# A change to a kernel

A Trainium2 kernel in raw Bass. Each change is traced through the code before it is run; then its result is given, and at the end why.

## The inputs

From the reference program:

~~~python
D_MODEL = 2048
BATCH = 1
SEQ = 256
DEPTH = 1
GRID_W = 64
GM_GROUPS = 8
GM_HEAD = 128
GM_WIDTH = GM_GROUPS * GM_HEAD
CHUNK = 128
NA_HEADS = 16
NA_HEAD_DIM = 64
NA_WIDTH = NA_HEADS * NA_HEAD_DIM
NA_KR = 8
NA_KC = 16
N_BRANCH = 2
IN_COLS = 2 * GM_WIDTH + 3 * NA_WIDTH + N_BRANCH * D_MODEL
D_FF = 5504
CONV_W = 3
RMS_EPS = 1e-6
LN_EPS = 1e-5
NEG_INF = -1e30
DEPTH_2 = 2
CHUNK_2 = 64
N_MIXERS = 2
EPS = 1e-6
A_HEADS = 16
A_HEAD_DIM = 128
A_INNER = A_HEADS * A_HEAD_DIM
CONV_K = 4
B_HEADS = 16
B_HEAD_DIM = 128
B_INNER = B_HEADS * B_HEAD_DIM
LEFT_CHUNKS = 8
BAND = (LEFT_CHUNKS + 1) * CHUNK_2
REL_CLIP = 256
_drawn_inputs = setup_inputs
def setup_inputs(seed=0):
    out = dict(first_inputs(seed))
    for name, value in second_inputs(seed + 1).items():
        if name != "x":
            out[name + "_2"] = value
    return out
def setup_inputs(seed=0):
    import zlib
    import numpy as np
    out = dict(_drawn_inputs(seed))
    spreads = {}
    factors = {'gm_ln_b': 8.0,
     'conv_b': 6.715,
     'norm_w_2': 3.142,
     'a_out_norm_w_2': 5.311,
     'b_q_norm_w_2': 8.0,
     'b_k_norm_w_2': 8.0}
    for name, (base, spread) in spreads.items():
        noise = np.random.default_rng([zlib.crc32(name.encode()), seed]).standard_normal(out[name].shape)
        drawn = base * np.exp(spread * noise) if base else spread * noise
        out[name] = __import__('jax').numpy.asarray(drawn.astype(out[name].dtype))
    for name, factor in factors.items():
        out[name] = (out[name] * factor).astype(out[name].dtype)
    return out
~~~

## The kernel

This version passes the check below. Parts that the changes do not touch are left out, as marked.

~~~python
from contextlib import ExitStack
import concourse.bass as bass
from concourse import mybir
F32 = mybir.dt.float32
F32R = mybir.dt.float32r
U16 = mybir.dt.uint16
ACT = mybir.ActivationFunctionType
ALU = mybir.AluOpType
AX_X = mybir.AxisListType.X
P = 128
T = 256
TB = T // P
D = 2048
KD = D // P
GMW = 1024
# ... lines 16 to 18 left out
NKR, NKC, GRID = 8, 16, 64
# ... lines 20 to 24 left out
C = 64
# ... lines 26 to 31 left out
FOUR = [4] * 4
# ... lines 33 to 36 left out
def stream_plan():
# ... lines 38 to 43 left out
    for _ in range(2):
# ... lines 45 to 51 left out
    for t, loads, act, k0, width, begins, ends_ in parts:
        k, n = 0, sum(loads)
        for load in loads:
            first = (load + 1) // 2
# ... lines 56 to 68 left out
T_A = T_DOWN2 + 4
T_B = T_A + 20
N_TILES = T_B + 20
# ... lines 72 to 80 stand in the diff
    return i - 8
def band_turn(gi, kind):
    if kind == "q" and gi == 0:
        return BAND_TURNS
    if kind == "q":
        return BAND_TURNS + 5 * (gi - 1) + 4
    return BAND_TURNS + 5 * gi + {"k": 1, "p0": 2, "p1": 3, "y": 5}[kind]
# ... lines 88 to 101 left out
def program(nc, ins, out, parts=4):
    last_tile = {1: T_UP1, 2: T_A, 3: T_B, 4: N_TILES}[parts]
    last_half = TILE_END[last_tile - 1]
    with ExitStack() as ctx:
        sems = {}
        def S(name):
            if name not in sems:
                sems[name] = ctx.enter_context(nc.semaphore(name))
            return sems[name]
# ... lines 111 to 155 left out
        z_stage = Region(y_at + nbytes([P, 12, T])).put("z_stage", [P, HG, T])
        late_planes = Region(y_at + nbytes([P, KD + 12, T])).put("late_planes", [P, TB, 2, 512], U16)
        G = [[ctx.enter_context(nc.psum_tensor(f"gemm{a}{tb}", [P, 512], F32)) for tb in range(TB)] for a in range(2)]
        AX = [ctx.enter_context(nc.psum_tensor(f"aux{i}", [P, 512], F32)) for i in range(4)]
# ... lines 160 to 182 left out
        early = Region(r.at - 3 * nbytes([P, GMW]))
# ... lines 184 to 205 left out
        tok = r.put("tok", [P, TB, 512])
# ... lines 207 to 268 left out
        bva = r.put("bva", [P, TB, 512])
# ... lines 270 to 277 left out
        W = dict(zip(("in", "branch", "out", "up", "down", "a_in", "a_out", "b_in", "b_out"),
# ... lines 279 to 281 left out
        planes = r.put("row_planes", [P, TB, 2, 512], U16)
# ... lines 283 to 287 left out
        SKEW, BAND = 7 * P, 2 * P + C
        na_skew = nc.dram_tensor("na_bias_copies", (NAH, GRID, SKEW), F32, kind="Internal").ap()
# ... lines 290 to 292 left out
        band_skew = nc.dram_tensor("band_bias_copies", (H, C, BAND), F32, kind="Internal").ap()
# ... lines 294 to 297 left out
        def _(sp):
            count = [0]
            def tile(name, loads, col, k0=0, turn=0, halves=0, width=512, between=None, before=None, ready=None, behind=None):
                k = k0
                for j, n in enumerate([size for load in loads for size in ((load + 1) // 2, load // 2)]):
                    if before and j in before:
                        before[j]()
                    if between and k == 2:
                        sp.wait_ge(S("x_landed0"), 16)
                    if between and k > 2:
                        between(k // 2)
                    m = count[0]
                    slot = m % RAW
                    if halves:
                        sp.wait_ge(S("gains_landed"), 16 * 4)
                    if m >= RAW:
                        sp.wait_ge(S("lo_done"), turn * halves + (m - RAW + 1))
                    src = W[name][k * P:(k + n) * P, :]
                    if name == "up":
                        src = src.rearrange("(k p) (two f) -> p k two f", p=P, two=2)[:, :, :, bass.ds(col, width // 2)]
                        if ready and j in ready:
                            ready[j]()
                        for two in range(2):
                            sp.dma_start(raw[:, slot, 0:n, two * (width // 2):(two + 1) * (width // 2)],
                                         src[:, :, two, :]).then_inc(S(f"w_landed{slot}"), 16)
                    else:
                        src = src.rearrange("(k p) n -> p k n", p=P)[:, :, bass.ds(col, width)]
                        if ready and j in ready:
                            ready[j]()
                        sp.dma_start(raw[:, slot, 0:n, 0:width], src).then_inc(S(f"w_landed{slot}"), 16)
                    if behind and j in behind:
                        behind[j]()
                    count[0] += 1
                    k += n
            def loop(turns, halves, per_turn):
                before = count[0]
# ... lines 334 to 337 left out
            def keep_planes(src, i, slot, event="planes_written"):
                sp.wait_ge(S("planes"), i + 1)
                sp.dma_start(row_planes[slot].rearrange("(t p) w c -> p t (w c)", p=P),
                             src[:, :, :, :].rearrange("p t w c -> p t (w c)")).then_inc(S(event), 16)
            def kept(i):
                sp.wait_ge(S("planes_written"), written(i) * 16 + 16)
            def turn_planes(dst, slot, event="planes_turned"):
                sp.dma_start_transpose(dst[:, :, :].bitcast(U16),
                                       row_planes[slot].rearrange("t w c -> (t w) c")).then_inc(S(event), 16)
# ... lines 347 to 352 left out
            def load_bias(u, j):
# ... lines 354 to 357 left out
                src = bass.AP(tensor=na_skew.tensor, offset=(2 * u + h) * GRID * SKEW + (1 - a) * P + GRID - 1,
# ... lines 359 to 371 left out
            def na_turn(at):
# ... lines 373 to 383 left out
                if at == 14:
                    return dict(before={0: lambda: p_keep(1)}, ready={0: lambda: na_wait(even, 3)}, behind={0: lambda: p_spread(0)})
                if at == 16:
                    return dict(before={0: lambda: keep_planes(na_planes[2], NA_TURNS["q1"], 0, rows)},
                                ready={1: lambda: na_wait(odd, 1)}, behind={1: lambda: p_spread(1)})
                if at == 20:
                    return dict(before={0: lambda: p_keep(2)}, ready={0: lambda: na_wait(rows, 1)}, behind={0: lambda: turn_planes(qT, 0)})
                if at == 22:
                    return dict(before={1: lambda: p_keep(3)}, ready={1: lambda: na_wait(even, 4)}, behind={1: lambda: p_spread(2)})
                if at == 24:
                    return dict(before={1: lambda: keep_planes(na_planes[2], NA_TURNS["k1"], 1, rows)})
                if at == 26:
                    return dict(ready={0: lambda: na_wait(odd, 2)}, behind={0: lambda: p_spread(3)})
                if at == 30:
                    return dict(ready={0: lambda: na_wait(rows, 2)}, behind={0: lambda: turn_planes(kT, 1)})
                if at == 38:
                    return dict(before={1: lambda: p_keep(4)})
                if at == 42:
                    return dict(before={0: lambda: p_keep(5)}, ready={0: lambda: na_wait(even, 5)}, behind={0: lambda: p_spread(4)})
                if at == 44:
                    return dict(ready={1: lambda: na_wait(odd, 3)}, behind={1: lambda: p_spread(5)})
# ... lines 405 to 408 left out
                if at == 52:
                    return dict(ready={0: lambda: na_wait(even, 6, 3)}, behind={0: lambda: p_spread(6)})
                if at == 54:
                    return dict(ready={1: lambda: na_wait(odd, 4)}, behind={1: lambda: p_spread(7)})
                return {}
            def x_piece(b):
                cols = slice(b * 256, (b + 1) * 256)
                sp.dma_start(x[:, :, cols], ins["x"][0, :, cols].rearrange("(t p) c -> p t c", p=P)).then_inc(S(f"x_landed{b}"), 16)
            tile("in", FOUR, GMW, between=x_piece)
            for j, v in enumerate((ins["norm_ffn"], ins["norm_w_2"][0], ins["norm_w_2"][1], ins["norm_final_cols"])):
                sp.dma_start(gains[:, 1 + j, :], v).then_inc(S("gains_landed"), 16)
            sp.dma_start(lng[:, :], ins["gm_ln_g"][0].partition_broadcast(P)).then_inc(S("consts_landed"), 16)
            sp.dma_start(lnb[:, :], ins["gm_ln_b"][0].partition_broadcast(P)).then_inc(S("consts_landed"), 16)
            tile("in", [4, 4], GMW + 512)
            sp.dma_start(wsT[:, :, :], ins["gm_w_s"]).then_inc(S("consts_landed"), 16)
            sp.dma_start(bsT[:, :], ins["gm_b_s"]).then_inc(S("consts_landed"), 16)
            tile("in", [4, 4], GMW + 512, 8)
            sp.dma_start(taps[:, 0:3, :], ins["conv_k"]).then_inc(S("consts_landed"), 16)
            sp.dma_start(taps[:, 3, :], ins["conv_b"]).then_inc(S("consts_landed"), 16)
            sp.dma_start(ctap[:, :, :], ins["a_conv_w_2"]).then_inc(S("consts_landed"), 16)
            for j, n in enumerate(("a_out_norm_w_2", "b_q_norm_w_2", "b_k_norm_w_2")):
                sp.dma_start(head_gains[:, j:j + 1], ins[n]).then_inc(S("consts_landed"), 16)
# ... lines 431 to 452 left out
            if parts >= 2:
# ... lines 454 to 456 left out
                tile("up", FOUR, UP1 * 256, width=256)
                loop(UP2 - 1, 8, lambda i, kw: tile("up", FOUR, i * 256 + (UP1 * 256 + P), **kw))
                for i in range(4):
                    tile("down", DOWN2, i * 512, 2 * UP1, **(turn_rows(X_TURNS[2] + i - 1, 8) if i else {}))
            def k_turn(gi):
                return dict(before={2: lambda: keep_planes(planes, band_turn(gi, "k"), 1)},
                            ready={4: lambda: kept(band_turn(gi, "k"))}, behind={4: lambda: turn_planes(bkT, 1)})
            def v_turn(gi):
                def ready():
                    kept(V_TURNS[gi])
                    if gi == 2:
# ... lines 468 to 485 stand in the diff
                keep_planes((planes, y_planes)[pr], band_turn(gi, f"p{pr}"), 3 + pr)
            def p_turn(gi, pr):
                turn_planes(bpT[pr], 3 + pr, f"p_turned{pr}")
            def p_turns(gi):
                return dict(before={1: lambda: p_write(gi, 0), 4: lambda: p_write(gi, 1)},
                            ready={2: lambda: kept(band_turn(gi, "p0")), 6: lambda: kept(band_turn(gi, "p1"))},
                            behind={2: lambda: p_turn(gi, 0), 6: lambda: p_turn(gi, 1)})
            def q_and_y_turn(gi):
                return dict(before={2: lambda: keep_planes(planes, band_turn(gi + 1, "q"), 0),
                                    5: lambda: keep_planes(y_planes, band_turn(gi, "y"), 2)},
                            ready={4: lambda: kept(band_turn(gi + 1, "q")), 7: lambda: kept(band_turn(gi, "y"))},
                            behind={4: lambda: turn_planes(bqT, 0), 7: lambda: turn_planes(y_stage, 2, "y_turned")})
            for name, part in (("a", 3), ("b", 4)):
                if parts >= part:
                    for j in range(3):
                        for k in range(4):
# ... lines 502 to 506 left out
                            if name == "b" and (j, k) == (0, 0):
                                hooks = dict(ready={0: lambda: kept(X_TURNS[3] + 1)}, behind={0: lambda: turn_planes(end_stage[1], 1, "p_turned0")},
                                             before={1: lambda: x_write(2)})
                            if name == "b" and (j, k) == (0, 1):
                                hooks = dict(ready={1: lambda: kept(X_TURNS[3] + 2)}, behind={1: lambda: turn_planes(end_stage[2], 2, "p_turned1")})
                            tile(name + "_in", [4], j * D, 4 * k, **hooks)
                            if name == "b" and (j, k) == (2, 2):
                                turn_planes(bqT, 0)
                            if name == "b" and j:
                                if (j, k) == (1, 0):
                                    sp.wait_ge(S("band_cut"), 1)
                                    sp.wait_ge(S("band_copied"), 16)
                                a, w, h = j - 1, (P + C, 2 * P)[j - 1], k * HG
                                src = bass.AP(tensor=band_skew.tensor, offset=P - a * C + h * C * BAND,
# ... lines 521 to 529 stand in the diff
                                        behind={4: lambda: p_turn(3, 0)}),
                              1024: dict(before={0: lambda: p_write(3, 1)}, ready={2: lambda: kept(band_turn(3, "p1"))},
                                         behind={2: lambda: p_turn(3, 1)})}
                    for k0, loads in ((0, [4, 4, 4]), (12, [4])):
                        for col in (0, 512, 1024):
                            tile(name + "_out", loads, col, k0, **(last_p.get(col, {}) if name == "b" and k0 == 0 else {}))
                    tile(name + "_out", FOUR, 1536,
                         **(dict(before={4: lambda: x_write(0), 7: lambda: x_write(1)}, ready={6: lambda: kept(X_TURNS[3])},
                                 behind={6: lambda: turn_planes(end_stage[0], 0)}) if name == "a" and parts == 4 else {}))
            if parts == 2:
                sp.wait_ge(S("x_normed"), 4)
            for c in range(4):
                for tb in range(TB):
                    if parts == 4 and c == 3:
                        for j in range(2):
                            cols = slice(c * 512 + j * 256, c * 512 + (j + 1) * 256)
                            sp.wait_ge(S("last_sum"), tb * 2 + j + 1)
                            sp.dma_start(out[0, tb * P:(tb + 1) * P, cols], x[:, tb, cols]).then_inc(S("stored"), 16)
                        continue
                    if parts != 2:
                        sp.wait_ge(S(f"read_out{tb}"), last_tile - 3 + c)
                    cols = slice(c * 512, (c + 1) * 512)
                    sp.dma_start(out[0, tb * P:(tb + 1) * P, cols], x[:, tb, cols]).then_inc(S("stored"), 16)
            sp.wait_ge(S("stored"), 16 * (TB * 4 + (TB if parts == 4 else 0)))
# ... lines 554 to 562 left out
        def act_half(act, pl):
# ... lines 564 to 570 left out
            src, hi, _ = slots(m)
            nc.scalar.activation(hi, src, ACT.Copy).then_inc(S("hi_done"), 1)
            pl.m += 1
        def dve_half(dve, pl):
# ... lines 575 to 578 left out
            src, hi, lo = slots(m)
            nc.vector.tensor_tensor(lo, src, hi.bitcast(F32), ALU.subtract).then_inc(S("lo_done"), 1)
# ... lines 581 to 587 left out
        def pe_half(pe, pl):
# ... lines 589 to 600 left out
            _, wh, wl = slots(m)
# ... lines 602 to 618 left out
            order = [(k, tb) for k in range(h["n"]) for tb in range(TB)]
            if t == N_TILES - 1 and h["stop"]:
                order.sort(key=lambda at: at[1])
            for k, tb in () if is_up(t) else order:
# ... lines 623 to 626 left out
                nc.tensor.matmul(dst, xh, wh[:, k, :], start=False, stop=False)
                mm = nc.tensor.matmul(dst, xl, wh[:, k, :], start=False, stop=h["stop"] and k == h["n"] - 1)
                if t == N_TILES - 1 and h["stop"] and (k, tb) == (h["n"] - 1, 0):
# ... lines 630 to 639 stand in the diff
            return f"p_turned{s - 1}" if j == 3 and s else "planes_turned"
        def x_count(j, s):
            return 16 * (1 if j == 3 and s else turned(X_TURNS[j] + s + 1))
# ... lines 643 to 650 left out
        def run(half, halves, *sides):
            for _ in range(halves):
                half()
                for s in sides:
                    next(s, None)
# ... lines 656 to 660 left out
        def _(pool):
# ... lines 662 to 677 left out
            if parts >= 3:
                pool.wait_ge(S("read_out1"), T_UP1)
# ... lines 680 to 719 left out
                def delta(gi):
                    ready, free = pool.to_reg(gi * 3 + 2), pool.to_reg(gi * 4 + (T_A + 3))
                    pool.wait_ge(S("chunk_masks"), 1)
                    pool.wait_ge(S("c_silu"), ready)
# ... lines 724 to 742 left out
        def _(act):
# ... lines 744 to 746 left out
            none = iter(())
# ... lines 748 to 750 left out
            def words_apart(src, dst, i):
                words = src.bitcast(U16).rearrange("p t (c w) -> p t w c", w=2)
                for w in range(2):
                    e = A(dst[:, :, w, :], words[:, :, w, :], ACT.Copy)
                e.then_inc(S("planes"), 1)
# ... lines 756 to 770 left out
            def end_x():
                yield
                yield
                yield
                end_apart(0)
                yield
                yield
                end_apart(1)
                yield
                yield
                end_apart(2)
                yield
                yield
                yield
                for s in range(2):
                    x_hi(3, s, 0)
                    yield
                    x_hi(3, s, 1)
                    yield
# ... lines 790 to 793 left out
            def turn_x(j, s, c=None):
                yield
                if j != 2:
                    x_hi(j, 2, 0)
                    x_hi(j, 2, 1)
                yield
                if c is not None:
                    root(c)
                x_hi(j, s, 0)
                yield
                x_hi(j, s, 1)
                if c != 2:
                    yield
# ... lines 807 to 988 left out
            def up_read(t, n):
# ... lines 990 to 994 left out
                e.then_inc(S("read_out0"), 1)
# ... lines 996 to 1031 left out
            if parts >= 2:
                act.wait_ge(S("read_out1"), T_UP1 - 3)
# ... lines 1034 to 1039 left out
                act.dma_start(wab[:, :, :], W["a_in"][:, 4 * D:].rearrange("(k p) n -> p k n", p=P)).then_inc(S("ab_landed"), 16)
                feed_forward(T_UP2, UP1, UP2, DOWN2, 1)
            def sums_of_squares(src, dst, junk, event=None, after=None, blocks=range(TB)):
# ... lines 1043 to 1045 left out
                for tb in blocks:
                    for h in range(HG):
                        c = slice(h * HD, (h + 1) * HD)
                        e = A(junk[tb][:, c], src[:, tb, c], ACT.Square, accum_out=dst[:, tb, h:h + 1])
                if event:
                    e.then_inc(S(event), 1)
            def conv_side(gi, part):
                n = gi * 3 + part
                buf = xk if part == 1 else xc
# ... lines 1055 to 1067 stand in the diff
                yield
                yield
                act.wait_ge(S("c_conv"), n + 1)
# ... lines 1071 to 1074 left out
                act.wait_ge(S("c_back"), n + 1)
# ... lines 1076 to 1103 left out
            def v_apart(gi):
                yield
                yield
                act.wait_ge(S("read_out1"), T_A + 4 * gi + 3)
                act.wait_ge(S("planes_written"), 16 * written(V_TURNS[gi]))
# ... lines 1109 to 1121 stand in the diff
                yield
            def delta(gi):
                more = gi < 3
                for _ in range(3):
                    yield
                if more:
# ... lines 1128 to 1181 left out
            def read_rows(t, part, bufs, norm, planes_read=0):
                tile_done(act, pl, t)
                if planes_read:
                    act.wait_ge(S("planes"), planes_read)
                if part == 3:
                    for tb in range(TB):
# ... lines 1188 to 1194 stand in the diff
                        finish(first)
                        act.wait_ge(S("rstd_done"), norm + 1)
# ... lines 1197 to 1210 stand in the diff
                read_rows(t0 + 15, 3, bufs, norm)
                run(half, 18, s, g)
                finish(g)
                run(half, 6, out_turned)
                run(half, 8, out_turned)
            def renorm():
                turns = turn_x(2, 3, 2)
                yield from turns
                yield
                for k in range(4):
                    act.wait_ge(S("x_normed"), k + 1)
                    tb, e = k // 2, k % 2
                    cols = slice(e * 1024, (e + 1) * 1024)
                    i = A(x_squares[:, tb, cols], x[:, tb, cols], ACT.Square, accum_out=squares[:, tb, e:e + 1])
                    if k < 3:
                        yield
                i.then_inc(S("x_squared"), 1)
                root(3)
            def decays():
# ... lines 1230 to 1256 left out
                A(edec[:, :, :], edec[:, :, :], ACT.Exp).then_inc(S("decays"), 1)
# ... lines 1258 to 1264 left out
                yield
                act.wait_ge(S("d_arg0"), 1)
                for tb in range(TB):
# ... lines 1268 to 1274 stand in the diff
                n = gi * 2 + part
                if part == 2:
                    return
                i = band_turn(gi, "qk"[part])
                sums_of_squares(tok, bss, [bsq[:, tb, :] for tb in range(TB)], "b_sums", ("read_out1", gi * 4 + (T_B + part + 1)))
# ... lines 1280 to 1285 left out
                act.wait_ge(S("planes_written"), written(i) * 16)
# ... lines 1287 to 1289 left out
            def band(gi):
                for _ in range(5):
                    yield
                act.wait_ge(S("planes_turned"), (turned(BAND_TURNS) + 2 * gi) * 16)
# ... lines 1294 to 1319 left out
                else:
                    words_apart(by[:, :, :], y_planes, band_turn(gi, "y"))
                    for _ in range(8):
                        yield
                    act.wait_ge(S("y_turned"), gi * 16 + 16)
# ... lines 1325 to 1331 stand in the diff
            half = lambda: dve_half(dve, pl)
            V = nc.vector
            none = iter(())
# ... lines 1335 to 1358 left out
            def turn_x(j, s, c=None):
                dve.drain()
                x_pieces(s, 0)
                yield
                x_pieces(s, 1)
                if c is not None:
                    mean_squares(c)
                if j != 2:
                    x_lo(j, 2, 0)
                    x_lo(j, 2, 1)
                yield
                if c is not None:
                    inverse_root(c)
                x_lo(j, s, 0)
                yield
                x_lo(j, s, 1)
                if c != 2:
                    yield
# ... lines 1377 to 1398 left out
            def turn_three(j):
                for step in range(8):
                    s, tb = step // 2, step % 2
                    if s < 3:
                        dve.drain()
                        x_pieces(s, tb)
                    if s >= 2:
                        x_lo(j, s - 2, tb)
                    yield
# ... lines 1408 to 1549 left out
            for n in range(4):
# ... lines 1551 to 1557 left out
                cols = slice(n * 512, (n + 1) * 512)
# ... lines 1559 to 1567 left out
            def add_tile(t, at):
                tile_done(dve, pl, t)
                for tb in range(TB):
                    dst = x[:, tb, bass.ds(at, 512)]
                    src = AX[tb] if t in IN_AUX else G[t % 2][tb]
# ... lines 1573 to 1578 left out
            def up_side(t, blk0, kt, n, width=2):
                w = width
                dve.wait_ge(S("read_out0"), pl.tiles(t + 1))
                for i in range(2 * w):
                    e = V.tensor_tensor(ut[:, i, :], up_banks(t)[i][:, 0:T], ut[:, i, :], ALU.add)
                e.then_inc(S("read_out1"), 1)
# ... lines 1585 to 1644 left out
            def factors(gi):
# ... lines 1646 to 1651 left out
                dve.wait_ge(S("decays"), 1)
# ... lines 1653 to 1659 left out
            def conv_side(gi, part):
                n = gi * 3 + part
                buf = xk if part == 1 else xc
                yield
                for b in range(2):
                    dve.wait_ge(S("c_mid"), n * 2 + b + 1)
# ... lines 1666 to 1672 stand in the diff
                        if tap < 2:
                            dve.drain()
                    if b == 0:
                        yield
                i.then_inc(S("c_conv"), 1)
# ... lines 1678 to 1680 left out
                if part == 2:
                    dve.wait_ge(S("c_back"), n + 1)
# ... lines 1683 to 1714 left out
                sums(view(Zb, 0, [[b * b, BASE // (2 * b)]] * (b < 8) + [[1, b], [b, b]]), b)
            def right_part(b, event=None):
                pair = 2 * b * (BASE + 1)
# ... lines 1718 to 1724 stand in the diff
                V.scalar_tensor_tensor(out=zT_lo[:, at, :], in0=z_stage[:, :, :], scalar=head_gains[:, 0:1],
                                       in1=zT_hi[:, at, :].bitcast(F32), op0=ALU.mult, op1=ALU.subtract).then_inc(S("z_lo"), 1)
                yield
            def delta(gi):
                more = gi < 3
# ... lines 1730 to 1841 left out
                V.tensor_copy(tmp[:, 1, :], AX[3][:, :]).then_inc(S("d_scan_out"), 1)
                yield
                dve.wait_ge(S("d_scan_o_out"), gi * 2 + 2)
# ... lines 1845 to 1851 stand in the diff
                V.tensor_tensor(sso[:, :, :], sso[:, :, :], fac[:, 1, :, :], ALU.mult)
                dve.drain()
                V.tensor_scalar(sso[:, :, :], sso[:, :, :], RMS_EPS, None, ALU.add).then_inc(S("d_o_mean"), 1)
# ... lines 1855 to 1877 left out
            def read_rows(t, part, bufs, norm, planes_read=0):
                if part < 3:
                    tile_done(dve, pl, t)
                    if planes_read:
# ... lines 1882 to 1888 stand in the diff
                        finish(first)
                    read_rows(t0 + part, part, bufs, norm, band_turn(0, "q") + 1 if norm == 4 and part == 1 else 0)
# ... lines 1891 to 1903 stand in the diff
                run(half, 18, g, s)
                finish(g)
                for s in range(3):
                    run(half, 2)
                    add_tile(t0 + 16 + s, s * 512)
                run(half, 8, out_turned)
                if norm == 4:
                    dve.wait_ge(S("first_rows"), 1)
                    for tb in range(TB):
                        if tb:
                            tile_done(dve, pl, t0 + 19)
                        for j in range(2):
                            dst = x[:, tb, 1536 + j * 256:1536 + (j + 1) * 256]
                            V.tensor_tensor(dst, dst, G[(t0 + 19) % 2][tb][:, j * 256:(j + 1) * 256], ALU.add).then_inc(S("last_sum"), 1)
                else:
                    add_tile(t0 + 19, 1536)
            def renorm():
                turns = turn_x(2, 3, 2)
                next(turns)
                dve.wait_ge(S("chunk_masks"), 1)
                V.tensor_reduce(ident4[:, :], ident[:, :].rearrange("p (j c) -> p c j", j=4), AX_X, ALU.add).then_inc(S("ident4"), 1)
                V.tensor_reduce(own[:, :], pick[:, :, :], AX_X, ALU.add)
                V.tensor_reduce(less[:, :], pick[:, :, :], AX_X, ALU.add, negate=True)
                yield
                yield from turns
                dve.wait_ge(S("nf_landed"), 16)
                dve.wait_ge(S("hT_turned"), 8 + 2 + 2)
                for k in range(4):
                    tb, e = k // 2, k % 2
                    cols = slice(e * 1024, (e + 1) * 1024)
                    V.scalar_tensor_tensor(out=x[:, tb, cols], in0=x[:, tb, cols], scalar=rstd[:, 2, tb:tb + 1],
                                           in1=nf[:, cols], op0=ALU.mult, op1=ALU.mult).then_inc(S("x_normed"), 1)
                    yield
                dve.wait_ge(S("x_squared"), 1)
                V.tensor_tensor(rms[:, 3, :], squares[:, :, 0], squares[:, :, 1], ALU.add)
                dve.drain()
                V.tensor_scalar(rms[:, 3, :], rms[:, 3, :], 1.0 / D, RMS_EPS, ALU.mult, ALU.add).then_inc(S("meansq"), 1)
                dve.wait_ge(S("rooted"), 4)
                V.reciprocal(rstd[:, 3, :], rms[:, 3, :])
                dve.drain()
                V.tensor_tensor(rstd[:, 3, :], rstd[:, 3, :], rstd[:, 2, :], ALU.mult).then_inc(S("rstd_done"), 1)
                dve.drain()
            def decays():
# ... lines 1947 to 1981 left out
                dve.drain()
                V.tensor_tensor(edec[:, :, :], gx[:, :, :], AX[3][:, P:P + TB * H].rearrange("p (t h) -> p t h", t=TB),
# ... lines 1984 to 1990 stand in the diff
                n = gi * 2 + part
                if part == 2:
# ... lines 1993 to 2000 left out
                scaled(tok, tok, bss[:, :, :]).then_inc(S("b_normed"), 1)
# ... lines 2002 to 2004 left out
            def band(gi):
# ... lines 2006 to 2051 left out
                dve.wait_ge(S("read_out1"), gi * 4 + T_B + 4)
# ... lines 2053 to 2065 left out
                else:
                    for _ in range(9):
                        yield
                    dve.wait_ge(S("z_hi"), gi + 5)
                    at = bass.ds(gi * HG, HG)
                    V.tensor_tensor(zT_lo[:, at, :], y_stage[:, :, :], zT_hi[:, at, :].bitcast(F32),
# ... lines 2072 to 2078 stand in the diff
            half = lambda: pe_half(pe, pl)
            none = iter(())
            MM, turn = nc.tensor.matmul, nc.tensor.transpose
            def turn_rows(src, banks, event, at=0):
                for i, b in enumerate(banks):
                    for e in range(2):
                        for tb in range(TB):
                            c = (at + 2 * i + e) * P
                            m = turn(AX[b][:, e * T + tb * P:e * T + (tb + 1) * P], src[:, tb, c:c + P], ident[:, :])
# ... lines 2088 to 2093 left out
            def turn_x(j, s, t):
                yield
                pe.wait_ge(S("read_out0"), t + 1)
                pe.wait_ge(S("read_out1"), t + 1)
                x_turned(j, s, 0)
                x_turned(j, s, 1)
                yield
                yield
                yield
# ... lines 2103 to 2143 left out
            def attend():
                def scores(n):
                    if n % 2 == 0:
                        pe.wait_ge(S("planes_turned"), 16 * (2 + n))
# ... lines 2148 to 2161 left out
                def values(n):
                    pe.wait_ge(S("na_max"), 8 if n < 2 else 16)
                    if n == 0 or n == 2:
                        pe.wait_ge(S("read_out0"), 7 + 3 * (n // 2))
                        pe.wait_ge(S("read_out1"), 7 + 3 * (n // 2))
# ... lines 2167 to 2233 left out
            if parts >= 2:
                feed_forward(T_UP1, 0, UP1, DOWN1, 0)
# ... lines 2236 to 2249 stand in the diff
                yield
                yield
                pe.wait_ge(S("c_silu"), n + 1)
# ... lines 2253 to 2255 left out
                m.then_inc(S("c_back"), 1)
# ... lines 2257 to 2260 left out
            def delta(gi):
                def gram(rhs):
                    for tb in range(TB):
                        for h in range(HG):
                            cols = slice(tb * P, (tb + 1) * P)
                            m = MM(AX[tb][:, h * P:(h + 1) * P], xk[:, h, cols], rhs[:, h, cols], start=True, stop=True)
                    m.then_inc(S("d_gram"), 1)
                more = gi < 3
# ... lines 2269 to 2279 left out
                for l in range(2):
                    n, turned = gi * 2 + l + 1, gi * 3 + l + 1
                    pe.wait_ge(S("chunk_masks"), 1)
                    pe.wait_ge(S("d_level"), n)
                    pe.wait_ge(S("d_T"), turned)
# ... lines 2285 to 2298 left out
                n, turned, one = gi * 2 + 2, gi * 3 + 3, gi * 2 + 1
                pe.wait_ge(S("chunk_masks"), 1)
                pe.wait_ge(S("d_T"), turned)
# ... lines 2302 to 2359 left out
            def stack(t0, side, group, z_done, norm, second, out_turned):
                for part in range(3):
                    if part == 0:
                        first_tile("hT_lo_done", 8 * norm, turn_x(norm, 3, t0 - 1))
                    else:
                        run(half, 8, side(0, part - 1), second)
                finish(second)
                for i in range(3):
                    g = group(i)
                    run(half, 8, g)
                    for part in range(3):
                        run(half, 8, side(i + 1, part - 1) if part else side(i, 2), g)
                    finish(g)
                g, s = group(3), side(3, 2)
                run(half, 6, g)
                run(half, 2, s, g)
                run(half, 18, s, g)
                finish(g)
                pe.wait_ge(S("z_lo"), z_done)
                run(half, 6)
                run(half, 8, out_turned)
            def decays():
# ... lines 2382 to 2499 left out
~~~

## The check

Each version is built for the chip and then run in the instruction-level simulator with its race detector on. The run must end, and the outputs must be finite and agree with the reference within bounds. A version can fail by a data race, a semaphore race, a deadlock, NaN or inf, wrong values, a read of memory that it has not written, or a refusal by the build. The simulator fills memory that was never written with NaN and refuses most reads of bytes that still belong to an earlier tile. The race detector takes semaphore waits and drains, with what follows from them, as order. Queue order serves between TensorE's matmuls and transposes, except in the row-tile case below; on another engine it does not order a compute instruction's write after an earlier compute instruction's read, whatever the distance. It also counts as data races, when nothing orders them, two engines on one PSUM bank and 32-partition quadrant, reads included; two matmuls from different row tiles of one tiling mode into one bank and quadrant; and two Pool instructions in which different Q7 cores both read or both write the same 16 partitions, the cores being counted from each operand's start partition. A wait on an engine's compute instruction covers its earlier compute instructions. Most reads of SBUF or PSUM bytes last written under another tensor's name are refused, padding included.

## Change 1, to the kernel above

~~~diff
--- before.py
+++ after.py
@@ -72,9 +72,9 @@
 IN_AUX = (T_A + 18, T_B + 18)
 assert len(TILE_END) == N_TILES
 NA_TURNS = {"q0": 0, "k0": 1, 0: 2, 1: 3, "q1": 4, 2: 5, 3: 6, "k1": 7, 4: 8, 5: 9, 6: 10, 7: 11}
-MERGE_TURNS, X_TURNS = (12, 13, 14), {1: 15, 2: 18, 3: 26}
-V_TURNS, Z_TURNS = (21, 22, 24), (23, 25)
-BAND_TURNS = 29
+MERGE_TURNS, X_TURNS = (12, 13, 14), {1: 15, 2: 18, 3: 29}
+V_TURNS, Q_TURNS, Z_TURNS = (21, 23, 26), (22, 24, 27), (25, 28)
+BAND_TURNS = 32
 def written(i):
     return i - 6
 def turned(i):
@@ -468,18 +468,25 @@
                         sp.wait_ge(S("z_lo"), 1)
                 return dict(before={1: lambda: keep_planes(late_planes, V_TURNS[gi], 0)},
                             ready={3: ready}, behind={3: lambda: turn_planes(z_stage, 0)})
+            def q_and_z_write(gi):
+                def ready():
+                    kept(Q_TURNS[gi])
+                    sp.wait_ge(S("c_conv"), gi * 3 + 3)
+                writes = {1: lambda: keep_planes(late_planes, Q_TURNS[gi], 1)}
+                if gi:
+                    writes[5] = lambda: keep_planes(late_planes, Z_TURNS[gi - 1], 2)
+                return dict(before=writes, ready={3: ready}, behind={3: lambda: turn_planes(z_stage, 1)})
             def z_turn(gi):
                 def ready():
                     kept(Z_TURNS[gi])
-                    sp.wait_ge(S("c_conv"), gi * 3 + 6)
-                return dict(before={2: lambda: keep_planes(late_planes, Z_TURNS[gi], 1)},
-                            ready={5: ready}, behind={5: lambda: turn_planes(z_stage, 1)})
+                    sp.wait_ge(S("c_conv"), gi * 3 + 7)
+                return dict(ready={1: ready}, behind={1: lambda: turn_planes(z_stage, 2)})
             def a_turns(i, j):
                 if j == 0:
                     return v_turn(i)
-                if j == 1 and i:
-                    return z_turn(i - 1)
-                return {}
+                if j == 1:
+                    return q_and_z_write(i)
+                return z_turn(i - 1) if i else {}
             def x_write(s):
                 keep_planes(end_planes[s], X_TURNS[3] + s, s)
             def p_write(gi, pr):
@@ -521,9 +528,12 @@
                                               ap=[[BAND - 1, C], [C * BAND, HG], [1, w]])
                                 sp.dma_start(bbias[a * C:(a + 1) * C, h:h + HG, 0:w], src).then_inc(S("band_landed"), 16)
                     for i in range(3):
-                        tile(name + "_in", FOUR, i * 512 + 3 * D, **(k_turn(i) if name == "b" else {}))
+                        cols = [3 * D, 512, D + 512, 2 * D + 512]
+                        if name == "a":
+                            cols[:2] = cols[1::-1]
+                        tile(name + "_in", FOUR, i * 512 + cols[0], **(k_turn(i) if name == "b" else {}))
                         for j in range(3):
-                            tile(name + "_in", FOUR, i * 512 + (j * D + 512),
+                            tile(name + "_in", FOUR, i * 512 + cols[1 + j],
                                  **(a_turns(i, j) if name == "a" else {1: p_turns, 2: q_and_y_turn}[j](i) if j else {}))
                     tile(name + "_in", FOUR, 3 * 512 + 3 * D, **(k_turn(3) if name == "b" else {}))
                     last_p = {512: dict(before={3: lambda: p_write(3, 0)}, ready={4: lambda: kept(band_turn(3, "p0"))},
@@ -630,10 +640,11 @@
                     mm.then_inc(S("first_rows"), 1)
             mm.then_inc(S("half_done"), 1)
             pl.m += 1
-        def v_in_planes(gi, part):
-            return part == 2 and gi < 3
-        def turned_rows(gi, part):
-            return gi * 2 + part
+        def row_turn(gi, part):
+            return {(0, 2): V_TURNS[0], (1, 2): V_TURNS[1], (2, 2): V_TURNS[2],
+                    (1, 0): Q_TURNS[0], (2, 0): Q_TURNS[1], (3, 0): Q_TURNS[2]}.get((gi, part))
+        def rows_turned(gi, part):
+            return sum(row_turn(n // 3, n % 3) is None for n in range(gi * 3 + part))
         def in_planes(j, s):
             return j in X_TURNS and s < 3
         def x_event(j, s):
@@ -1055,13 +1066,15 @@
                 yield
                 if part == 2:
                     act.wait_ge(S("d_kept"), gi + 1)
-                if v_in_planes(gi, part):
-                    act.wait_ge(S("planes_turned"), 16 * turned(V_TURNS[gi] + 1))
+                by_dma = row_turn(gi, part)
+                if by_dma:
+                    act.wait_ge(S("c_back"), n)
+                    act.wait_ge(S("planes_turned"), 16 * turned(by_dma + 1))
                 for b in range(2):
-                    if not v_in_planes(gi, part):
-                        act.wait_ge(S("c_turned"), turned_rows(gi, part) * 2 + b + 1)
+                    if not by_dma:
+                        act.wait_ge(S("c_turned"), rows_turned(gi, part) * 2 + b + 1)
                     for e in range(2):
-                        src = z_stage[:, 2 * b + e, :] if v_in_planes(gi, part) else AX[b][:, e * T:(e + 1) * T]
+                        src = z_stage[:, 2 * b + e, :] if by_dma else AX[b][:, e * T:(e + 1) * T]
                         i = A(buf[:, 2 * b + e, :], src, ACT.Copy,
                               scale=ctap[:, 3, bass.ds(gi * HG + (part * H + 2 * b + e), 1)])
                     i.then_inc(S("c_mid"), 1)
@@ -1109,13 +1122,21 @@
                 act.drain()
                 words_apart(tok[:, :, :], late_planes, V_TURNS[gi])
                 yield
+            def q_apart(gi):
+                for _ in range(10):
+                    yield
+                act.wait_ge(S("read_out1"), T_A + 4 * gi)
+                act.wait_ge(S("planes_written"), 16 * written(Q_TURNS[gi - 1]))
+                act.drain()
+                words_apart(tok[:, :, :], late_planes, Q_TURNS[gi - 1])
+                yield
             def z_late(gi):
-                for _ in range(11):
+                for _ in range(14):
                     yield
                 act.wait_ge(S("d_y"), gi + 1)
                 act.wait_ge(S("planes_written"), 16 * written(Z_TURNS[gi]))
                 words_apart(tmp[:, :, :], late_planes, Z_TURNS[gi])
-                for _ in range(8):
+                for _ in range(13):
                     yield
                 act.wait_ge(S("planes_turned"), 16 * turned(Z_TURNS[gi] + 1))
                 A(zT_hi[:, gi * HG:(gi + 1) * HG, :], z_stage[:, :, :], ACT.Copy, scale=head_gains[:, 0:1]).then_inc(S("z_hi"), 1)
@@ -1188,7 +1209,7 @@
                         A(zs[:, tb, :], G[t % 2][tb][:, :], ACT.Silu, scale=rstd[:, norm, tb:tb + 1]).then_inc(S(f"read_out{tb}"), 1)
                 else:
                     A(bufs[part][:, 0, :], G[t % 2][0][:, :], ACT.Copy, scale=rstd[:, norm, 0:1]).then_inc(S("read_out0"), 1)
-            def stack(t0, side, group, bufs, norm, first, second, out_turned, early, late):
+            def stack(t0, side, group, bufs, norm, first, second, out_turned, order, early, late):
                 for part in range(3):
                     run(half, 8, side(0, part - 1) if part else first, second if part else none)
                     if part == 0:
@@ -1197,14 +1218,12 @@
                     read_rows(t0 + part, part, bufs, norm)
                 finish(second)
                 for i in range(3):
-                    g, e, l = group(i), early(i), late(i - 1) if i else none
-                    run(half, 8, e, l, g)
-                    read_rows(t0 + 4 * i + 3, 3, bufs, norm)
-                    for part in range(3):
-                        run(half, 8, side(i + 1, part - 1) if part else side(i, 2), l, g)
-                        if part == 2:
+                    g, e, q, l = group(i), early(i), early(i + 1, 0), late(i - 1) if i else none
+                    for j, part in enumerate(order):
+                        run(half, 8, (none, side(i, 2), side(i + 1, 0), side(i + 1, 1))[j], e, q, l, g)
+                        if j == 3:
                             finish(g)
-                        read_rows(t0 + 4 * i + 4 + part, part, bufs, norm, V_TURNS[i] + 1 if norm == 3 and part == 0 else 0)
+                        read_rows(t0 + 4 * i + 3 + j, part, bufs, norm, {0: V_TURNS[i] + 1, 2: Q_TURNS[i] + 1}.get(j, 0) if norm == 3 else 0)
                 g, s = group(3), side(3, 2)
                 run(half, 6, g)
                 run(half, 2, s, g)
@@ -1268,7 +1287,7 @@
                     A(dec[:, tb * HG:(tb + 1) * HG, :], AX[2 + tb][:, :].rearrange("p (a c) -> p a c", c=P), ACT.Exp)
                 yield
             if parts >= 3:
-                stack(T_A, conv_side, delta, (tok, tok, tok), 3, renorm(), decays(), end_x(), v_apart, z_late)
+                stack(T_A, conv_side, delta, (tok, tok, tok), 3, renorm(), decays(), end_x(), (0, 3, 1, 2), lambda gi, part=2: (q_apart, v_apart)[part // 2](gi), z_late)
             elif parts == 2:
                 finish(renorm())
             def rows_side(gi, part):
@@ -1325,7 +1344,7 @@
                     A(zT_hi[:, bass.ds(gi * HG, HG), :], y_stage[:, :, :], ACT.Copy).then_inc(S("z_hi"), 1)
                 yield
             if parts >= 4:
-                stack(T_B, rows_side, band, (tok, tok, bva), 4, turn_x(3, 3, 4), none, none, lambda gi: none, lambda gi: none)
+                stack(T_B, rows_side, band, (tok, tok, bva), 4, turn_x(3, 3, 4), none, none, (3, 0, 1, 2), lambda gi, part=2: none, lambda gi: none)
         @block.vector
         def _(dve):
             pl = Place()
@@ -1666,7 +1685,7 @@
                     for tap in range(3):
                         for e in range(2):
                             back = 3 - tap
-                            src = z_stage[:, 2 * b + e, :] if v_in_planes(gi, part) else AX[b][:, e * T:(e + 1) * T]
+                            src = z_stage[:, 2 * b + e, :] if row_turn(gi, part) else AX[b][:, e * T:(e + 1) * T]
                             i = V.scalar_tensor_tensor(out=buf[:, 2 * b + e, back:], in0=src[:, 0:T - back],
                                                        scalar=ctap[:, tap, bass.ds(gi * HG + (part * H + 2 * b + e), 1)],
                                                        in1=buf[:, 2 * b + e, back:], op0=ALU.mult, op1=ALU.add)
@@ -1718,7 +1737,7 @@
                 rows_by_cols(b, Xb, b * (BASE + 1), pair, Zb, 0, b * b, 1, b)
                 sums(view(Xb, b * BASE, [[pair, BASE // (2 * b)]] * (b < 8) + [[BASE, b], [1, b]]), b, event)
             def z_late(gi):
-                for _ in range(22):
+                for _ in range(29):
                     yield
                 dve.wait_ge(S("z_hi"), gi + 1)
                 at = slice(gi * HG, (gi + 1) * HG)
@@ -1845,7 +1864,7 @@
                 dve.wait_ge(S("d_scan"), gi * 5 + 5)
                 V.tensor_tensor(o_rows[:, 1, :], o_rows[:, 1, :], AX[3][:, :], ALU.add).then_inc(S("d_scan_out"), 1)
                 dve.drain()
-                dve.wait_ge(S("read_out1"), gi * 4 + T_A + 4)
+                dve.wait_ge(S("read_out1"), gi * 4 + (T_A + 5 if more else T_A + 4))
                 V.tensor_tensor(tmp[:, :, :], o_rows[:, :, :], zs[:, :, :], ALU.mult)
                 yield
                 dve.wait_ge(S("d_o_sums"), gi + 1)
@@ -1882,7 +1901,7 @@
                         dve.wait_ge(S("planes"), planes_read)
                     V.tensor_scalar(bufs[part][:, 1, :], G[t % 2][1][:, :], rstd[:, norm, 1:2], None,
                                     ALU.mult).then_inc(S("read_out1"), 1)
-            def stack(t0, side, group, bufs, norm, first, second, out_turned, late):
+            def stack(t0, side, group, bufs, norm, first, second, out_turned, order, late):
                 for part in range(3):
                     run(half, 8, second if part else none, side(0, part - 1) if part else first)
                     if part == 0:
@@ -1891,13 +1910,12 @@
                 finish(second)
                 for i in range(3):
                     g, l = group(i), late(i - 1) if i else none
-                    run(half, 8, l, g)
-                    for part in range(3):
-                        run(half, 8, l, g, side(i + 1, part - 1) if part else side(i, 2))
-                        if part == 2:
+                    for j, part in enumerate(order):
+                        run(half, 8, l, g, (none, side(i, 2), side(i + 1, 0), side(i + 1, 1))[j])
+                        if j == 3:
                             finish(g)
-                        held = (band_turn(i, "k") + 1, band_turn(i + 1, "q") + 1, 0)[part] if norm == 4 else (V_TURNS[i] + 1, 0, 0)[part]
-                        read_rows(t0 + 4 * i + 4 + part, part, bufs, norm, held)
+                        held = {1: band_turn(i, "k") + 1, 2: band_turn(i + 1, "q") + 1} if norm == 4 else {0: V_TURNS[i] + 1, 2: Q_TURNS[i] + 1}
+                        read_rows(t0 + 4 * i + 3 + j, part, bufs, norm, held.get(j, 0))
                 g, s = group(3), side(3, 2)
                 run(half, 6, g)
                 run(half, 2, g, s)
@@ -1984,7 +2002,7 @@
                                 ALU.subtract).then_inc(S("g_rest"), 1)
                 yield
             if parts >= 3:
-                stack(T_A, conv_side, delta, (tok, tok, tok), 3, renorm(), decays(), turn_three(3), z_late)
+                stack(T_A, conv_side, delta, (tok, tok, tok), 3, renorm(), decays(), turn_three(3), (0, 3, 1, 2), z_late)
             elif parts == 2:
                 finish(renorm())
             def rows_side(gi, part):
@@ -2072,7 +2090,7 @@
                                     ALU.subtract).then_inc(S("z_lo"), 1)
                 yield
             if parts >= 4:
-                stack(T_B, rows_side, band, (tok, tok, bva), 4, turn_x(3, 3, 4), none, none, lambda gi: none)
+                stack(T_B, rows_side, band, (tok, tok, bva), 4, turn_x(3, 3, 4), none, none, (3, 0, 1, 2), lambda gi: none)
         @block.tensor
         def _(pe):
             pl = Place()
@@ -2236,14 +2254,16 @@
                 feed_forward(T_UP2, UP1, UP2, DOWN2, 1)
             def conv_side(gi, part):
                 n = gi * 3 + part
-                t = gi * 4 + (T_A + part + 1)
-                pe.wait_ge(S("read_out0"), t)
-                pe.wait_ge(S("read_out1"), t)
+                by_dma = row_turn(gi, part)
+                if not by_dma:
+                    t = gi * 4 + (T_A + part + 1)
+                    pe.wait_ge(S("read_out0"), t)
+                    pe.wait_ge(S("read_out1"), t)
                 if gi or part:
                     pe.wait_ge(S("d_sums" if part else "d_v_rows"), gi * 2 + part)
                 if part == 2:
                     pe.wait_ge(S("d_gram_out"), gi * 2 + 2)
-                for i in range(0 if v_in_planes(gi, part) else 2):
+                for i in range(0 if by_dma else 2):
                     turn_rows(tok, (i,), "c_turned", 2 * i)
                 yield
                 yield
~~~

### Trace

1. Hunks in order.
- Numbering: V 21/23/26, Q 22/24/27, Z 25/28, `X_TURNS[3]` 29, `BAND_TURNS` 32.
- SP: `q_and_z_write` added, `z_turn` moved; slots 1 and 2 of `row_planes`, `late_planes`, `z_stage`.
- SP: columns of mixer a swapped.
- `row_turn`, `rows_turned` replace two helpers.
- Act: `conv_side` gets `c_back` and the Q source; `q_apart` added; `z_late` delayed; `stack` takes `order`.
- DVE: Q source, `z_late` 29 yields, `zs` wait, `held` map.
- PE: `conv_side` skips Q turns and, for DMA parts, the `read_out` waits.

2. Do columns and read order agree? `cols[1::-1]` of `[3D,512,D+512,2D+512]` is `[512,3D]`, so iteration i loads part 0 of group i+1, part 3 of group i, then parts 1 and 2. Act and DVE use `(0, 3, 1, 2)` with tile `t0 + 4*i + 3 + j`. Mixer b keeps `(3, 0, 1, 2)`. They agree. Q of group g is tile T_A+4g-1, so `T_A + 4 * gi` is its count; V is tile T_A+4g+2, count T_A+4g+3.

3. Are the turn numbers met in order? Number the halves of an iteration 0 to 31, eight per tile.
- Act: `v_apart` acts at 2, `q_apart` (ten yields) at 10, `z_late` (fourteen) at 14.
- SP: V write before load 9, Q before 17, Z before 21. Turns come behind loads 11, 19 and 25.
- Over i=0,1,2 both sides give V0 Q0, V1 Q1 Z0, V2 Q2 Z1, which is 21 to 28. `written` and `turned` therefore stay dense, and 29 to 31 and 32 follow.

4. Could SP and Act block each other? SP before load 17 needs `planes` from Act's half 10, and before 21 from half 14; both lie some halves back. In the other direction, Act at 14 waits `planes_written` 16*written(25) = 16*19, whose last write SP issues before load 17. Load 16 must be issued first, needing `lo_done` relative 17-RAW; halves up to 14 can finish, so RAW of 2 suffices by that count. Act's Q conv at 17 waits for the turn behind load 19: load 19 needs 20-RAW, and halves through 17 give 18, so again 2. The V pair (9 against 11) has the same distance. Act at 27 waits for the turn behind 25, already behind it. DVE `z_late` acts at 29, inside 32. No cycle appears here.

5. `z_stage` reuse: can a turn overwrite unread data?
- Q turn waits `c_conv` gi*3+3, the V conv of that group (n = gi*3+2).
- Z0 waits 7, which is n=6, conv (2,0) reading Q1; Z1 waits 10, which is n=9, conv (3,0) reading Q2.
- V2 waits `z_lo` 1, covering Z0.
- V1 after Q0 has no explicit wait. Act's conv (1,0) waits `c_conv` n+1 before `v_apart(1)` raises `planes`, and SP's write waits `planes`; that chain covers DVE's reads.
The SP loads at these waits are 19 and 25, while the convs sit near halves 10 and 18, so they are reachable.

6. `late_planes` and the row slots. Each writer waits `planes_written` through the preceding turn, so the DMA's read is over. V, Q and Z use slots 0, 1 and 2; a rewrite follows Act's wait on the previous turn's completion. Q and Z transposes both issue from SP, one stream; the Z turn also follows the Q conv.

7. Is `tok` overwritten early? Part 0 at j=0 is held by `V_TURNS[i] + 1` on both engines. Part 3 at j=1 goes to `zs`. Part 1 at j=2 is held by `Q_TURNS[i] + 1` on both. Part 2 at j=3 follows `tile_done`, after PE's turns of part 1 in PE order. `q_apart` drains and waits `read_out1` before reading DVE's half.

8. `read_out1` is incremented by DVE for parts 0 to 2 and by Act for part 3. Could Act's increment stand in for DVE's of the preceding part 0? In iteration i Act's `q_apart` waits for T_A+4(i+1), DVE's increment, at half 10, before Act's part 3 read at the end of half 15. Could DVE's part 1 increment precede Act's? DVE's conv (i+1,0) waits `c_mid`, which Act raises after its part 3 read. Ordered both ways.

9. Turned counts. `rows_turned`: (0,0) 0, (0,1) 1, (1,1) 2, (2,1) 3, (3,1) 4, (3,2) 5. PE turns exactly those six, two banks each. The entries of `row_turn` are nonzero, so the truth tests hold.

10. `xc` for Q: without a PE turn, what orders Act's overwrite against PE's reads? `c_back` >= n = gi*3 covers the previous V turned back. DVE's part 2 wait of n+1 = gi*3+3 shows three counts a group. PE reaches that near half 10, Act at 17. For V, n is part 1's count, from the previous iteration, and `d_kept` remains. The removed PE waits on `read_out` guarded `tok`, no longer read; PE still waits `d_v_rows` or `d_sums`, then `c_silu`, which follows both engines' conv.

11. Operands: DVE reads `z_stage` and `buf`, both fp32 SBUF from partition 0; legal, and no quadrant mismatch. The turn has written all of `z_stage` before the read.

12. The `zs` wait: `read_out1` >= gi*4+T_A+5 is tile T_A+4gi+4, part 3. For gi=3 it is T_A+16, tile T_A+15. DVE must reach it at half 15 or later, since Act's read needs PE's tile and that needs DVE's halves up to 15. The yields before it are left out. The line stands after the last scan count `gi * 5 + 5`, near the end of `delta`, which suggests a late half but does not prove it.

13. `tmp`: Act now reads it at 14 instead of 11. DVE's guard before rewriting it in the next `delta` is left out, so that step is not settled; printed lines show no unguarded write at an early half.

14. Weighing: no fault follows from the printed lines. The riskiest new access is the Z turn into `z_stage` after Q, closed by `gi * 3 + 7`. The residual risks are a deadlock at the `zs` wait and a race or stall on `tmp`, both in unseen positions. A pass is expected.

Verdict before the run: it passes the check (chance of passing: 77 in 100).

### Result

The version passed the check.

## Why change 1 passed

A near version failed with a data race:

~~~text
RaceCondition: Single-core race (core 0)
READ(end_planes0_177) without proper synchronization with prior op WRITE(end_planes0_177) which is Activation instruction #1363, but this READ is only synchronized with Activation instructions through #1362. The current op is SDMA packets on HWDGE queue of SP (qSPDynamicHW) engines 0,1,2,3,4,5,6,7,8,9,10,11,12,13,14,15 (#922 on engine 0).
Prior Instruction I-5269 : ACT Activation wait:S[read_out1]>=77 out=[dt.uint16@end_planes0_177_set:[[2048, 128], [1024, 2], [1, 512]]] in=[dt.uint16@x_rows_52_set:[[8192, 128], [4096, 2], [2, 512]], 0, 1, 0] func=ActivationFunctionType.Copy 
[cut]
~~~

From that version to this one:

~~~diff
--- before.py
+++ after.py
@@ -73,5 +73,5 @@
 assert len(TILE_END) == N_TILES
 NA_TURNS = {"q0": 0, "k0": 1, 0: 2, 1: 3, "q1": 4, 2: 5, 3: 6, "k1": 7, 4: 8, 5: 9, 6: 10, 7: 11}
-MERGE_TURNS, X_TURNS = (12, 13, 14), {1: 15, 2: 18, 3: 26}
+MERGE_TURNS, X_TURNS = (12, 13, 14), {1: 15, 2: 18, 3: 29}
 V_TURNS, Q_TURNS, Z_TURNS = (21, 23, 26), (22, 24, 27), (25, 28)
 BAND_TURNS = 32
~~~

The easiest place to break was the shared counter `planes`. `keep_planes` waits for `planes` at turn number + 1, so every `words_apart` needs the number of its place in Act's order. The old kernel ended its V and Z turns at 25 and gave `X_TURNS[3]` 26. The change adds three increments through `q_apart`: V, Q and Z turns now fill 21 to 28 in the order V0 Q0 V1 Q1 Z0 V2 Q2 Z1. The three end blocks must therefore be 29, 30 and 31, which `{1: 15, 2: 18, 3: 29}` gives, and `BAND_TURNS = 32` follows.

With 26 kept, `x_write(0)` waits for `planes` 27, which V turn 26 already supplies; blocks 1 and 2 wait for 28 and 29, supplied by turns 27 and 28. Nothing then holds SP's DMA behind the write of `end_planes[0]`. The message names that pair: a read of `end_planes0_177` on SP's queue against the Act Copy `I-5269`, Activation #1363, with the read synchronized only through #1362. With 29, the first wait is for 30, which that block's own increment supplies.

The deciding rule is the code's: a turn's count on `planes` must include the increment of the `words_apart` that it waits for. The message shows the consequence.

The trace in hindsight. The forecast was right. Step 3 decided it: it listed the eight turns in order, 21 to 28, and placed 29 to 31 and 32 after them. It did not follow `x_write` to its wait, and the last step named the Z turn into `z_stage` as the riskiest access instead. Step 11's fp32 claim for `z_stage` and `buf` rests on a default dtype that is not printed. Steps 12 and 13 rested on left-out lines and said so; the pass settles, for the simulated run, that the `zs` wait does not deadlock and that `tmp` is not raced. Nothing is shown for the chip.

To carry over. When a change adds producers to a counter shared by numbered events, recount every later event's number, down to each wait that uses it; a stale number is met by earlier increments and does not hold the waiter behind the event it was meant for.
